# A change to a kernel

A Trainium2 kernel in Tile for eight cores. Each change is traced through the code before it is run; then its result is given, and at the end why.

## The inputs

From the reference program:

~~~python
D_MODEL = 2048
BATCH = 1
SEQ = 256
DEPTH = 2
RET_HEADS = 8
RET_QK_DIM = D_MODEL // 16
RET_V_DIM = 2 * RET_QK_DIM
RET_QK_WIDTH = RET_HEADS * RET_QK_DIM
RET_V_WIDTH = RET_HEADS * RET_V_DIM
RET_CHUNK = 128
RET_ROT_BASE = 10000.0
SWA_HEAD_DIM = 64
SWA_Q_HEADS = D_MODEL // SWA_HEAD_DIM
SWA_KV_HEADS = 8
SWA_Q_WIDTH = SWA_Q_HEADS * SWA_HEAD_DIM
SWA_KV_WIDTH = SWA_KV_HEADS * SWA_HEAD_DIM
SWA_WINDOW = 128
SWA_BLOCK = 128
IN_SPLITS = (RET_QK_WIDTH, RET_QK_WIDTH, RET_V_WIDTH, RET_V_WIDTH,
             SWA_Q_WIDTH, SWA_KV_WIDTH, SWA_KV_WIDTH, SWA_Q_WIDTH,
             D_MODEL, D_MODEL)
IN_WIDTH = sum(IN_SPLITS)
EPS = 1e-6
kernel_name = "hybrid_retention_swa_sink_adaln"
_drawn_inputs = setup_float32
def setup_float32(seed: int = 0) -> dict:
    key = jax.random.key(0)
    ks = jax.random.split(key, 14)
    d = D_MODEL
    f32 = jnp.float32
    nrm = lambda k, shape: jax.random.normal(k, shape, f32)
    return {
        "x": nrm(ks[0], (BATCH, SEQ, d)),
        "c": nrm(ks[1], (BATCH, d)),
        "norm_w": 1.0 + 0.02 * nrm(ks[2], (DEPTH, d)),
        "ada_w": nrm(ks[3], (DEPTH, d, 3 * d)) * (0.5 * d ** -0.5),
        "ada_b": 0.01 * nrm(ks[4], (DEPTH, 3 * d)),
        "w_in": nrm(ks[5], (DEPTH, d, IN_WIDTH)) * (d ** -0.5),
        "ret_gn_w": 1.0 + 0.02 * nrm(ks[6], (DEPTH, RET_V_WIDTH)),
        "attn_sinks": nrm(ks[7], (DEPTH, SWA_Q_HEADS)),
        "w_ret_o": nrm(ks[8], (DEPTH, RET_V_WIDTH, d)) * (RET_V_WIDTH ** -0.5),
        "w_swa_o": nrm(ks[9], (DEPTH, SWA_Q_WIDTH, d)) * (SWA_Q_WIDTH ** -0.5),
        "w_out": nrm(ks[10], (DEPTH, d, d)) * (d ** -0.5),
        "final_norm_w": 1.0 + 0.02 * nrm(ks[11], (d,)),
    }
def setup_float32(seed=0):
    import zlib
    import numpy as np
    out = dict(_drawn_inputs(seed))
    spreads = {}
    factors = {'norm_w': 8.0, 'ada_b': 7.167, 'ret_gn_w': 8.0, 'attn_sinks': 8.0, 'final_norm_w': 2.909}
    for name, (base, spread) in spreads.items():
        noise = np.random.default_rng([zlib.crc32(name.encode()), seed]).standard_normal(out[name].shape)
        drawn = base * np.exp(spread * noise) if base else spread * noise
        out[name] = __import__('jax').numpy.asarray(drawn.astype(out[name].dtype))
    for name, factor in factors.items():
        out[name] = (out[name] * factor).astype(out[name].dtype)
    return out
def setup_inputs():
    return {k: jnp.asarray(v).astype(jnp.bfloat16) for k, v in setup_float32(0).items()}
~~~

## The kernel

This version passes the check below. Parts that the changes do not touch are left out, as marked.

~~~python
import numpy as np
import ml_dtypes
import concourse.bass as bass
from concourse import mybir
BF = mybir.dt.bfloat16
HF = mybir.dt.float16
F32 = mybir.dt.float32
ALU = mybir.AluOpType
ACT = mybir.ActivationFunctionType
AX = mybir.AxisListType
D = 2048
EPS = 1e-6
# ... lines 13 to 15 left out
def _tables():
    half = 64
    inv = 1.0 / (10000.0 ** np.linspace(0.0, 1.0, half, dtype=np.float32).astype(np.float64))
    pos = np.arange(256, dtype=np.float64)
    ang = inv[:, None] * pos[None, :]
    cos = np.concatenate([np.cos(ang), np.cos(ang)], 0).astype(np.float32)
    sin = np.concatenate([np.sin(ang), -np.sin(ang)], 0).astype(np.float32)
    rot = np.concatenate([cos, sin], 1)
    h = np.arange(8, dtype=np.float64)
    log_g = np.log1p(-np.exp2(-5.0 - h))
    m = np.arange(128)[:, None]
    n = np.arange(128)[None, :]
    dec = np.zeros((8, 128, 2, 128))
    for i in range(8):
        dec[i, :, 0] = np.exp(log_g[i] * (n + 128 - m))
        dec[i, :, 1] = np.where(n >= m, np.exp(log_g[i] * np.maximum(n - m, 0)), 0.0)
    dec = (dec * 128 ** -0.5 / 64).astype(np.float32).reshape(8 * 128, 256)
    q = np.arange(128)[:, None]
# ... lines 34 to 40 stand in the diff
    PS = bass.MemoryType.PSUM
    groups = [list(range(8))]
    out = outs[0]
    if len(out.shape) == 3:
        out = out[0]
    x = ins["x"][0]
    rot_np, dec_np, mask_np, ident_np = _tables()
    rot_d = nc.inline_tensor(rot_np, name="rot_tab")
# ... lines 49 to 56 stand in the diff
        tc.tile_pool(name="xch", bufs=1) as xp_,
        tc.tile_pool(name="wk", bufs=2) as kp,
        tc.tile_pool(name="psP", bufs=3, space=PS) as psP,
        tc.tile_pool(name="psA", bufs=4, space=PS) as psA,
        tc.tile_pool(name="psM", bufs=1, space=PS) as psM,
    ):
        hist = []
        def load(dst, src):
            i = nc.sync.dma_start(out=dst, in_=src)
            if len(hist) >= WINDOW:
                tc.add_manual_dep(
                    i.ins, hist[-WINDOW].ins.name,
                    mybir.DependencyInfo(mybir.DependencyClass.Sync, mybir.DependencyReason.DATA),
                    reason="load window")
            hist.append(i)
        def load_cols(dst, mat, col0, width, kper=None):
            v = mat.rearrange("(k p) n -> p k n", p=128)
            if kper is None:
                kper = max(1, min(16, 1024 // width))
            for k0 in range(0, 16, kper):
                load(dst[:, k0:k0 + kper, :], v[:, k0:k0 + kper, bass.ds(sp * width + col0, width)])
# ... lines 78 to 83 stand in the diff
            v = vec2d.rearrange("a (r p) -> a r p", p=128)
            for i in range(a):
                nc.scalar.dma_start(out=rows[r0 + 2 * i:r0 + 2 * i + 2, :], in_=v[i, bass.ds(ap_ * 2, 2), :])
        NW, GN, AB, FN = 16, 20, 24, 36
        vec_rows(AB, ins["ada_b"].rearrange("l (t n) -> (l t) n", t=3), 12)
        vec_rows(NW, ins["norm_w"], 4)
        nc.scalar.dma_start(out=xo[:], in_=x.rearrange("(h p) d -> p h d", p=128)[:, :, bass.ds(ap_ * 256, 256)])
        vec_rows(GN, ins["ret_gn_w"], 4)
        vec_rows(FN, ins["final_norm_w"].rearrange("(a n) -> a n", a=1), 2)
        sink_b = cp.tile([128, 2, 4], BF, name="sink_b")
        for l in range(2):
            nc.scalar.dma_start(out=sink_b[:, l, :], in_=ins["attn_sinks"][l:l + 1, bass.ds(ap_ * 4, 4)].broadcast_to([128, 4]))
        ada = ins["ada_w"]
        ada_t = {}
        def load_ada(l, part):
            t = wp.tile([128, 16, 256], BF, name="ada", tag="ada%d" % (part % 2))
            load_cols(t, ada[l], part * D, 256)
            ada_t[l, part] = t
        WA, WG, WM, WO, WS, WX = {}, {}, {}, {}, {}, {}
        def load_A(l):
            w = ins["w_in"][l]
            t = wp.tile([128, 16, 896], BF, name="wA")
            load_cols(t[:, :, 0:128], w, 0, 128)
            load_cols(t[:, :, 128:256], w, 1024, 128)
            load_cols(t[:, :, 256:512], w, 6144, 256)
            load_cols(t[:, :, 512:576], w, 8192, 64)
            load_cols(t[:, :, 576:640], w, 8704, 64)
            load_cols(t[:, :, 640:896], w, 2048, 256)
            WA[l] = t
        def load_G(l):
            w = ins["w_in"][l]
            t = wp.tile([128, 16, 512], BF, name="wG")
            load_cols(t[:, :, 0:256], w, 4096, 256)
            load_cols(t[:, :, 256:512], w, 9216, 256)
            WG[l] = t
        def load_M(l):
            w = ins["w_in"][l]
            t = wp.tile([128, 16, 512], BF, name="wM")
            load_cols(t[:, :, 0:256], w, 11264, 256)
            load_cols(t[:, :, 256:512], w, 13312, 256)
            WM[l] = t
        def load_O(l):
            for dct, nm in ((WO, "w_ret_o"), (WS, "w_swa_o")):
                t = wp.tile([128, 16, 256], BF, name=nm)
                load_cols(t, ins[nm][l], 0, 256)
                dct[l] = t
        def load_X(l):
            t = wp.tile([128, 16, 256], BF, name="wX")
            load_cols(t, ins["w_out"][l], 0, 256)
            WX[l] = t
# ... lines 134 to 141 stand in the diff
        dec = cp.tile([128, 2, 128], F32, name="dec")
        nc.sync.dma_start(out=dec[:], in_=dec_d[bass.ds(sp * 128, 128), :].rearrange("p (a n) -> p a n", a=2))
# ... lines 144 to 167 stand in the diff
        nc.vector.memset(ones_b[:], 1.0)
        sink = cp.tile([128, 2, 4], F32, name="sink")
        nc.vector.tensor_copy(sink[:], sink_b[:])
        kz = []
        for l in range(2):
            t = cp.tile([128, 2, 256], HF, name="kz%d" % l)
            nc.vector.memset(t[:], 0.0)
            kz.append(t)
        crow = cp.tile([64, 128], F32, name="crow")
        nc.scalar.activation(crow[0:16, :], rows[0:16, :], ACT.Tanh, scale=0.5)
        nc.vector.scalar_tensor_tensor(crow[0:16, :], crow[0:16, :], 1.0, rows[0:16, :], ALU.add, ALU.mult)
        chl = cp.tile([64, 128], BF, name="chl")
        nc.vector.memset(chl[:], 0.0)
        nc.vector.tensor_scalar(crow[0:16, :], crow[0:16, :], 0.5, None, ALU.mult)
        nc.vector.tensor_copy(chl[0:16, :], crow[0:16, :])
        nc.vector.tensor_tensor(chl[32:48, :], crow[0:16, :], chl[0:16, :], ALU.subtract)
        ps_c = psM.tile([128, 64], BF, name="ps_c", tag="m")
        nc.tensor.transpose(ps_c[:], chl[:], ident[0:64, 0:64])
        cact = cp.tile([128, 16, 2], BF, name="cact")
        nc.vector.tensor_copy(cact[:].rearrange("p k t -> p t k"), ps_c[:].rearrange("p (t k) -> p t k", t=2)[:, :, 0:16])
        ps_v = psM.tile([128, 64], BF, name="ps_v", tag="m")
# ... lines 189 to 209 stand in the diff
                sem_i[0] += 1
                inc = cc.remote_dma_broadcast_einops(dst, src, remote_sem=s, repeat=pat)
                cc.wait_inc(s, inc, acquire=[dst])
            P3 = "R p c -> S p R c"
            P4 = "R p a c -> S p R a c"
            def matvec(l, part):
                ps = psM.tile([128, 2, 2], F32, name="ps_mod", tag="m")
                t = ada_t[l, part]
                for j in range(2):
                    for k in range(16):
                        nc.tensor.matmul(ps[:, j, :], lhsT=t[:, k, j * 128:(j + 1) * 128], rhs=cact[:, k, :],
                                         start=k == 0, stop=k == 15)
                r = kp.tile([128, 2], F32, name="modr")
                nc.vector.tensor_reduce(r[:], ps[:], AX.X, ALU.add)
                return r
            def bias(l, part):
# ... lines 226 to 242 stand in the diff
                t = cp.tile([128, 2], F32, name="gth%d" % l)
# ... lines 244 to 249 stand in the diff
                sq = kp.tile([128, 2, 128], HF, name="sq")
                nc.scalar.activation(sq[:], xT[l][:, :, hs], ACT.Square)
                ps = psM.tile([128, 1], F32, name="ps_ss", tag="m")
                for j in range(2):
                    nc.tensor.matmul(ps[:], lhsT=sq[:, j, :], rhs=ones_b[:], start=j == 0, stop=j == 1)
                pay = sX[l][h]
                nc.vector.tensor_copy(pay[:, 256:258].bitcast(F32), ps[:])
                if l < 2:
                    for j in range(2):
                        nc.scalar.activation(pay[:, j * 128:(j + 1) * 128], xT[l][:, j, hs], ACT.Copy, scale=scw[l][:, j:j + 1])
                else:
                    fx = kp.tile([128, 2, 128], HF, name="fx", tag="b256")
                    for j in range(2):
                        nc.vector.tensor_scalar(fx[:, j, :], xT[l][:, j, hs], vecs[:, FN + j:FN + j + 1], None, ALU.mult)
                    pt = psA.tile([128, 256], HF, name="pt_f", tag="a")
                    for j in range(2):
                        nc.tensor.transpose(pt[:, j * 128:(j + 1) * 128], fx[:, j, :], ident_h[:])
                    nc.scalar.copy(pay[:, 0:256], pt[:])
                gather(rX[l][h][:].bitcast(F32), pay[:].bitcast(F32), P3)
            ctx = {}
            def stats(l, h):
                r = rX[l][h]
                ms = kp.tile([128, 1], F32, name="ms")
                nc.vector.tensor_reduce(ms[:], r[:, :, 256:258].bitcast(F32).rearrange("p a b -> p (a b)"), AX.X, ALU.add)
                nc.vector.tensor_scalar(ms[:], ms[:], 1.0 / D, EPS, ALU.mult, ALU.add)
                rn = kp.tile([128, 1], F32, name="rn")
                nc.gpsimd.tensor_tensor(rn[:], ms[:], nhalf[:], ALU.pow)
                return ms, rn
            def recv_x(l, h):
                ms, rn = stats(l, h)
                hr = kp.tile([128, 1], F32, name="hr")
                nc.vector.tensor_scalar(hr[:], rn[:], 0.5, None, ALU.mult)
                sd = kp.tile([128, 1], F32, name="sd")
                nc.vector.tensor_tensor(sd[:], ms[:], rn[:], ALU.mult)
                dg = kp.tile([128, 2, 128], F32, name="dg")
                nc.vector.tensor_scalar(dg[:, 0, :], ident_f[:], sd[:], None, ALU.mult)
                nc.vector.tensor_scalar(dg[:, 1, :], ident_f[:], rn[:], None, ALU.mult)
                ps = psM.tile([128, 2, 128], F32, name="ps_bc", tag="m")
                nc.tensor.matmul(ps[:], lhsT=ones_f[:], rhs=dg[:], start=True, stop=True)
                bc = kp.tile([128, 2, 128], F32, name="bc")
                nc.scalar.copy(bc[:], ps[:])
                sbc, rbc = bc[:, 0, :], bc[:, 1, :]
                v = kp.tile([128, 16, 128], HF, name="v", tag="v")
                for k in range(16):
                    nc.vector.scalar_tensor_tensor(
                        v[:, k, :], sbc, rS[l][:, k // 2, (k % 2):(k % 2) + 1],
                        rX[l][h][:, k // 2, (k % 2) * 128:(k % 2) * 128 + 128], ALU.mult, ALU.add)
                rr = kp.tile([128, 2, 128], F32, name="rr")
# ... lines 298 to 356 stand in the diff
                n = h + 1
                ps = psA.tile([128, 2, 128], F32, name="ps_s", tag="a")
                for i in range(n):
# ... lines 360 to 365 stand in the diff
                bn = kp.tile([128, 6], F32, name="bn")
                nc.vector.bn_stats(bn[:], pr[:])
                mv = kp.tile([128, 2], F32, name="mv")
                nc.vector.bn_aggr(mv[:], bn[:])
                g = kp.tile([128, 1], F32, name="g")
                nc.vector.tensor_scalar(g[:], mv[:, 1:2], EPS / 4096, None, ALU.add)
                nc.gpsimd.tensor_tensor(g[:], g[:], nhalf[:], ALU.pow)
                nc.vector.tensor_tensor(g[:], g[:], c["hr"][:], ALU.mult)
                rg = kp.tile([128, 256], F32, name="rg", tag="f256")
# ... lines 375 to 380 stand in the diff
                for j in range(2):
                    o = GN + 2 * l + j
                    nc.scalar.activation(sR[l][h][:, j, :], pt[:, j, :], ACT.Copy, scale=vecs[:, o:o + 1])
                gather(rR[l][h][:], sR[l][h][:], P4)
            def att_swa(l, h):
                c = ctx[l, h]
                nk = 128 * (h + 1)
                k0 = 256 - nk
                mx = kp.tile([128, 4], F32, name="mx")
                pss = []
                for p in range(2):
# ... lines 392 to 398 stand in the diff
                nc.vector.tensor_tensor(mx[:], mx[:], sink[:, l, :], ALU.max)
                nc.vector.tensor_scalar(nm[:], mx[:], -1.0, None, ALU.mult)
                es = kp.tile([128, 4], F32, name="es")
                nc.vector.tensor_tensor(es[:], sink[:, l, :], nm[:], ALU.add)
                nc.scalar.activation(es[:], es[:], ACT.Exp)
                den = kp.tile([128, 4], F32, name="den")
                pb = kp.tile([128, 4, 256], HF, name="pb")
                for hd in range(4):
                    nc.scalar.activation(pb[:, hd, 0:nk], pss[hd // 2][:, hd % 2, 0:nk], ACT.Exp, bias=nm[:, hd:hd + 1],
                                         accum_out=den[:, hd:hd + 1])
# ... lines 409 to 422 stand in the diff
                        nc.tensor.matmul(po[:, hd, :], lhsT=pT[:, hd, b, :], rhs=ctx[l, b]["vv"][:, 0:64], start=b == 0, stop=b == nb - 1)
                ao = kp.tile([128, 4, 64], F32, name="ao", tag="f256")
# ... lines 425 to 435 stand in the diff
                for i, (w, r) in enumerate(((WO[l], rR[l][h]), (WS[l], rA[l][h]))):
                    for t in range(2):
# ... lines 438 to 443 stand in the diff
                gather(rM[l][h][:], sM[l][h][:], P4)
            def wout(l, h):
                hs = slice(h * 128, (h + 1) * 128)
                pw = psP.tile([128, 2, 128], F32, name="pw", tag="p")
                for t in range(2):
# ... lines 449 to 491 stand in the diff
                nc.vector.tensor_scalar(ot[:, 0:4], rX[2][h][:, 0:4, 0:256], rn[:], None, ALU.mult)
                nc.scalar.activation(ot[:, 4:8], rX[2][h][:, 4:8, 0:256], ACT.Copy, scale=rn[:])
                nc.sync.dma_start(out=out[h * 128:(h + 1) * 128, :], in_=ot[:].rearrange("p a b -> p (a b)"))
~~~

## The check

Each version is built for the chip and then run in the instruction-level simulator with its race detector on. The run must end, and the outputs must be finite and agree with the reference within bounds. A version can fail by a data race, a semaphore race, a deadlock, NaN or inf, wrong values, a read of memory that it has not written, or a refusal by the build. The simulator fills memory that was never written with NaN and refuses most reads of bytes that still belong to an earlier tile. Tile gives a tile its slot at its first write; tiles of one tag take their slots in the order in which the code first writes them, while other ready work may be reordered; a deadlock over slots is found when the kernel is built.

## Change 1, to the kernel above

~~~diff
--- before.py
+++ after.py
@@ -34,7 +34,7 @@
     k = np.arange(256)[None, :]
     dist = q + 128 - k
     mask = np.where((dist >= 0) & (dist < 128), 0.0, -1e30).astype(ml_dtypes.bfloat16)
-    ident = np.eye(128, dtype=np.float32)
+    ident = np.eye(128).astype(ml_dtypes.bfloat16)
     return rot, dec, mask, ident
 def kernel(tc, ins, outs):
     nc = tc.nc
@@ -49,8 +49,6 @@
     dec_d = nc.inline_tensor(dec_np, name="dec_tab")
     mask_d = nc.inline_tensor(mask_np, name="mask_tab")
     ident_d = nc.inline_tensor(ident_np, name="ident_tab")
-    sp = nc.sync.partition_id()
-    ap_ = nc.scalar.partition_id()
     with (
         tc.tile_pool(name="wt", bufs=1) as wp,
         tc.tile_pool(name="cst", bufs=1) as cp,
@@ -78,6 +76,15 @@
         rows = cp.tile([64, 128], BF, name="rows")
         nc.vector.memset(rows[:], 0.0)
         nc.scalar.dma_start(out=rows[0:16, :], in_=ins["c"].rearrange("a (k p) -> (a k) p", p=128))
+        ident = cp.tile([128, 128], BF, name="ident")
+        nc.sync.dma_start(out=ident[:], in_=ident_d[:, :])
+        xn = wp.tile([128, 2, 2048], BF, name="xn", tag="w_swa_o")
+        xv = x.rearrange("(h p) d -> p h d", p=128)
+        for h in range(2):
+            for q in range(2):
+                load(xn[:, h, q * 1024:(q + 1) * 1024], xv[:, h, q * 1024:(q + 1) * 1024])
+        sp = nc.sync.partition_id()
+        ap_ = nc.scalar.partition_id()
         xo = cp.tile([128, 2, 256], BF, name="xo")
         def vec_rows(r0, vec2d, n_rows):
             a = vec2d.shape[0]
@@ -134,8 +141,6 @@
         SH, SC, GT = 0, 1, 2
         load_ada(0, SC)
         load_ada(0, SH)
-        ident_f = cp.tile([128, 128], F32, name="ident_f")
-        nc.sync.dma_start(out=ident_f[:], in_=ident_d[:, :])
         rot = cp.tile([128, 512], F32, name="rot")
         nc.sync.dma_start(out=rot[:], in_=rot_d[:, :])
         load_A(0)
@@ -144,24 +149,30 @@
         mask = cp.tile([128, 256], BF, name="mask")
         nc.sync.dma_start(out=mask[:], in_=mask_d[:, :])
         load_G(0)
-        load_M(0)
-        load_O(0)
-        load_ada(0, GT)
-        load_X(0)
-        load_ada(1, SC)
-        load_ada(1, SH)
-        load_A(1)
-        load_G(1)
-        load_M(1)
-        load_O(1)
-        load_ada(1, GT)
-        load_X(1)
-        ident = cp.tile([128, 128], BF, name="ident")
-        nc.vector.tensor_copy(ident[:], ident_f[:])
+        t0 = wp.tile([128, 16, 256], F32, name="t0", tag="wM")
+        u0 = wp.tile([128, 16, 256], HF, name="u0", tag="ada1")
+        junk = wp.tile([128, 2048], BF, name="junk", tag="wX")
+        def late_loads():
+            load_M(0)
+            load_O(0)
+            load_ada(0, GT)
+            load_X(0)
+            load_ada(1, SC)
+            load_ada(1, SH)
+            load_A(1)
+            load_G(1)
+            load_M(1)
+            load_O(1)
+            load_ada(1, GT)
+            load_X(1)
+        ident_f = cp.tile([128, 128], F32, name="ident_f")
+        nc.vector.tensor_copy(ident_f[:], ident[:])
         ident_h = cp.tile([128, 128], HF, name="ident_h")
-        nc.vector.tensor_copy(ident_h[:], ident_f[:])
+        nc.vector.tensor_copy(ident_h[:], ident[:])
         ones_f = cp.tile([128, 128], F32, name="ones_f")
         nc.vector.memset(ones_f[:], 1.0)
+        half_f = cp.tile([128, 1], F32, name="half_f")
+        nc.vector.memset(half_f[:], 0.5)
         nhalf = cp.tile([128, 1], F32, name="nhalf")
         nc.vector.memset(nhalf[:], -0.5)
         ones_b = cp.tile([128, 1], HF, name="ones_b")
@@ -189,21 +200,21 @@
         nc.tensor.transpose(ps_v[:], rows[:], ident[0:64, 0:64])
         vecs = cp.tile([128, 64], F32, name="vecs")
         nc.vector.tensor_copy(vecs[:], ps_v[:])
-        rX = [[xp_.tile([128, 8, 258], HF, name="rX%d%d" % (l, h)) for h in range(2)] for l in range(2)]
+        rX = [[xp_.tile([128, 8, 258], HF, name="rX%d%d" % (l, h)) for h in range(2)] for l in range(1)]
         rR = [[xp_.tile([128, 8, 2, 128], HF, name="rR%d%d" % (l, h)) for h in range(2)] for l in range(1)]
         rA = [[xp_.tile([128, 8, 2, 128], HF, name="rA%d%d" % (l, h)) for h in range(2)] for l in range(1)]
         rM = [[xp_.tile([128, 8, 2, 128], HF, name="rM%d%d" % (l, h)) for h in range(2)] for l in range(1)]
-        rS = [xp_.tile([128, 8, 2], F32, name="rS%d" % l) for l in range(2)]
+        rS = [xp_.tile([128, 8, 4 - 2 * l], F32, name="rS%d" % l) for l in range(2)]
         sX = [[xp_.tile([128, 258], HF, name="sX%d%d" % (l, h)) for h in range(2)] for l in range(3)]
         sR = [[xp_.tile([128, 2, 128], HF, name="sR%d%d" % (l, h)) for h in range(2)] for l in range(1)] * 2
         sA = [[xp_.tile([128, 2, 128], HF, name="sA%d%d" % (l, h)) for h in range(2)] for l in range(1)] * 2
         sM = [[xp_.tile([128, 2, 128], HF, name="sM%d%d" % (l, h)) for h in range(2)] for l in range(1)] * 2
-        sS = [xp_.tile([128, 2], F32, name="sS%d" % l) for l in range(2)]
+        sS = [xp_.tile([128, 4 - 2 * l], F32, name="sS%d" % l) for l in range(2)]
         flat = lambda g: [t for r in g for t in (r if isinstance(r, list) else [r])]
         shared = [t[:] for t in flat(rX) + flat(rR) + flat(rA) + flat(rM) + rS]
-        rX.append(rX[0])
+        rX = rX * 3
         rR, rA, rM = rR * 2, rA * 2, rM * 2
-        with tc.collective(replica_groups=groups, shared_outs=shared, sems=6 + 12 + 2) as cc:
+        with tc.collective(replica_groups=groups, shared_outs=shared, sems=4 + 12 + 2) as cc:
             sem_i = [0]
             def gather(dst, src, pat):
                 s = cc.sems[sem_i[0]]
@@ -226,17 +237,17 @@
                 o = AB + (l * 3 + part) * 2
                 return vecs[:, o:o + 2]
             scw = {}
-            shall = {}
             gth = {}
             def mod_scale(l):
                 ps = matvec(l, SC)
                 t = cp.tile([128, 2], F32, name="scw%d" % l)
                 nc.vector.scalar_tensor_tensor(t[:], ps[:], 1.0, bias(l, SC), ALU.add, ALU.add)
-                nc.vector.tensor_tensor(t[:], t[:], vecs[:, NW + 2 * l:NW + 2 * l + 2], ALU.mult)
+                o = sS[l][:, 0:2] if l == 0 else t[:]
+                nc.vector.tensor_tensor(o, t[:], vecs[:, NW + 2 * l:NW + 2 * l + 2], ALU.mult)
                 scw[l] = t
             def mod_shift(l):
                 ps = matvec(l, SH)
-                nc.vector.tensor_tensor(sS[l][:], ps[:], bias(l, SH), ALU.add)
+                nc.vector.tensor_tensor(sS[l][:, 2 - 2 * l:4 - 2 * l], ps[:], bias(l, SH), ALU.add)
                 gather(rS[l][:], sS[l][:], P3)
             def mod_gate(l):
                 ps = matvec(l, GT)
@@ -244,6 +255,27 @@
                 nc.vector.tensor_tensor(t[:], ps[:], bias(l, GT), ALU.add)
                 nc.vector.tensor_scalar(t[:], t[:], 0.5, None, ALU.mult)
                 gth[l] = t
+            clock = [0.0]
+            bgs = []
+            def run(gen):
+                for dt in gen:
+                    clock[0] += dt
+                    for b in list(bgs):
+                        while b[1] <= clock[0]:
+                            try:
+                                b[1] = max(b[1], clock[0]) + next(b[0])
+                            except StopIteration:
+                                bgs.remove(b)
+                                break
+            def back(gen, delay=0.0):
+                bgs.append([gen, clock[0] + delay])
+            def flush():
+                while bgs:
+                    for b in list(bgs):
+                        try:
+                            next(b[0])
+                        except StopIteration:
+                            bgs.remove(b)
             xT = [cp.tile([128, 2, 256], F32, name="xT%d" % l) for l in range(3)]
             def send_x(l, h):
                 hs = slice(h * 128, (h + 1) * 128)
@@ -298,59 +330,97 @@
                 hs = slice(h * 128, (h + 1) * 128)
                 nc.vector.tensor_tensor(rr[:, 0, :], rot[:, hs], rbc, ALU.mult)
                 nc.vector.tensor_tensor(rr[:, 1, :], rot[:, 256 + h * 128:256 + (h + 1) * 128], rbc, ALU.mult)
-                ctx[l, h] = dict(v=v, rn=rn, hr=hr, rbc=rbc, rr=rr)
-            def proj_qv(l, h):
-                c = ctx[l, h]
-                v = c["v"]
+                ctx[l, h] = dict(v=lambda k, v=v: v[:, k, :], rn=rn, hr=hr, rbc=rbc, rr=(rr[:, 0, :], rr[:, 1, :]))
+            bc2 = lambda t: t.unsqueeze(1).broadcast_to([t.shape[0], 2, 128])
+            def proj_qv(l, order):
                 w = WA[l]
-                pq = psP.tile([128, 4, 128], F32, name="pq", tag="p")
-                for t in range(4):
+                for piece, h in order:
+                    c = ctx[l, h]
+                    v = c["v"]
+                    hs = slice(h * 128, (h + 1) * 128)
+                    rr, rbc = c["rr"], c["rbc"]
+                    if piece == 0:
+                        c["pq"] = psP.tile([128, 4, 128], F32, name="pq", tag="p")
+                    if piece == 4:
+                        c["pk"] = psP.tile([128, 512], F32, name="pk", tag="p")
+                    pq = c["pq"]
                     for k in range(16):
-                        nc.tensor.matmul(pq[:, t, :], lhsT=w[:, k, t * 128:(t + 1) * 128], rhs=v[:, k, :],
-                                         start=k == 0, stop=k == 15)
-                pk = psP.tile([128, 512], F32, name="pk", tag="p")
-                for k in range(16):
-                    nc.tensor.matmul(pk[:, 0:128], lhsT=w[:, k, 512:640], rhs=v[:, k, :], start=k == 0, stop=k == 15)
-                for k in range(16):
-                    nc.tensor.matmul(pk[:, 128:448], lhsT=v[:, k, :], rhs=w[:, k, 576:896], start=k == 0, stop=k == 15)
-                rr, rbc = c["rr"], c["rbc"]
-                a = kp.tile([128, 2, 128], F32, name="rot_a")
-                b = kp.tile([128, 2, 128], F32, name="rot_b")
-                bc2 = lambda t: t.unsqueeze(1).broadcast_to([t.shape[0], 2, 128])
-                nc.vector.tensor_tensor(a[:], pq[:, 0:2, :], bc2(rr[:, 0, :]), ALU.mult)
-                nc.vector.tensor_tensor(b[0:64], pq[64:128, 0:2, :], bc2(rr[64:128, 1, :]), ALU.mult)
-                nc.vector.tensor_tensor(b[64:128], pq[0:64, 0:2, :], bc2(rr[0:64, 1, :]), ALU.mult)
-                qk = cp.tile([128, 2, 128], HF, name="qk%d%d" % (l, h))
-                nc.vector.tensor_tensor(qk[:], a[:], b[:], ALU.add)
-                qs = kp.tile([128, 2, 128], HF, name="qs")
-                nc.vector.tensor_tensor(qs[:], pq[:, 2:4, :], bc2(rbc), ALU.mult)
-                hs = slice(h * 128, (h + 1) * 128)
-                nc.vector.scalar_tensor_tensor(kz[l][0:64, 0, hs], pk[0:64, 0:128], 0.125, rbc[0:64], ALU.mult, ALU.mult)
-                nc.vector.scalar_tensor_tensor(kz[l][64:128, 1, hs], pk[0:64, 0:128], 0.125, rbc[0:64], ALU.mult, ALU.mult)
-                vv = cp.tile([128, 320], HF, name="vv%d%d" % (l, h))
-                nc.scalar.activation(vv[:], pk[:, 128:448], ACT.Copy, scale=c["rn"][:])
-                c.update(qk=qk, qs=qs, vv=vv)
-            def proj_g(l, h):
-                c = ctx[l, h]
-                pg = psP.tile([128, 512], F32, name="pg", tag="p")
-                for k in range(16):
-                    nc.tensor.matmul(pg[:], lhsT=c["v"][:, k, :], rhs=WG[l][:, k, :], start=k == 0, stop=k == 15)
-                t = kp.tile([128, 512], F32, name="tg", tag="f512")
-                nc.scalar.activation(t[:], pg[:], ACT.Tanh, scale=c["hr"][:])
-                sg = kp.tile([128, 512], HF, name="sg")
-                nc.vector.scalar_tensor_tensor(sg[:], t[:], 1.0, pg[:], ALU.add, ALU.mult)
-                c["sg"] = sg
+                        if piece < 4:
+                            nc.tensor.matmul(pq[:, piece, :], lhsT=w[:, k, piece * 128:(piece + 1) * 128], rhs=v(k),
+                                             start=k == 0, stop=k == 15)
+                        elif piece == 4:
+                            nc.tensor.matmul(c["pk"][:, 0:128], lhsT=w[:, k, 512:640], rhs=v(k), start=k == 0, stop=k == 15)
+                        else:
+                            nc.tensor.matmul(c["pk"][:, 128:448], lhsT=v(k), rhs=w[:, k, 576:896], start=k == 0, stop=k == 15)
+                        if k % 4 == 3:
+                            yield 0.264 if piece < 5 else 0.66
+                    if piece == 1:
+                        a = kp.tile([128, 2, 128], F32, name="rot_a")
+                        b = kp.tile([128, 2, 128], F32, name="rot_b")
+                        nc.vector.tensor_tensor(a[:], pq[:, 0:2, :], bc2(rr[0]), ALU.mult)
+                        nc.vector.tensor_tensor(b[0:64], pq[64:128, 0:2, :], bc2(rr[1][64:128]), ALU.mult)
+                        nc.vector.tensor_tensor(b[64:128], pq[0:64, 0:2, :], bc2(rr[1][0:64]), ALU.mult)
+                        qk = cp.tile([128, 2, 128], HF, name="qk%d%d" % (l, h))
+                        nc.vector.tensor_tensor(qk[:], a[:], b[:], ALU.add)
+                        c["qk"] = qk
+                    elif piece == 3:
+                        if l == 0:
+                            hi = kp.tile([128, 2, 128], HF, name="qs")
+                            qs = kp.tile([128, 4, 128], HF, name="qhl", tag="v")
+                            nc.scalar.copy(hi[:], pq[:, 2:4, :])
+                            for e in range(2):
+                                er = slice(e * 64, e * 64 + 64)
+                                nc.vector.tensor_copy(qs[0:64, e::2, :], hi[er])
+                                nc.vector.tensor_tensor(qs[64:128, e::2, :], pq[er, 2:4, :], hi[er], ALU.subtract)
+                        else:
+                            qs = kp.tile([128, 2, 128], HF, name="qs")
+                            nc.vector.tensor_tensor(qs[:], pq[:, 2:4, :], bc2(rbc), ALU.mult)
+                        c["qs"] = qs
+                    elif piece == 4:
+                        pk = c["pk"]
+                        if l == 0:
+                            nc.scalar.activation(kz[l][0:64, 0, hs], pk[0:64, 0:128], ACT.Copy, scale=0.125)
+                            nc.scalar.activation(kz[l][64:128, 0, hs], pk[0:64, 0:128], ACT.Copy, scale=0.125)
+                            nc.vector.scalar_tensor_tensor(kz[l][0:64, 1, hs], pk[0:64, 0:128], 0.125, kz[l][0:64, 0, hs], ALU.mult, ALU.subtract)
+                            nc.vector.tensor_copy(kz[l][64:128, 1, hs], kz[l][0:64, 1, hs])
+                        else:
+                            nc.vector.scalar_tensor_tensor(kz[l][0:64, 0, hs], pk[0:64, 0:128], 0.125, rbc[0:64], ALU.mult, ALU.mult)
+                            nc.vector.scalar_tensor_tensor(kz[l][64:128, 1, hs], pk[0:64, 0:128], 0.125, rbc[0:64], ALU.mult, ALU.mult)
+                    elif piece == 5:
+                        vv = cp.tile([128, 320], HF, name="vv%d%d" % (l, h))
+                        nc.scalar.activation(vv[:], c["pk"][:, 128:448], ACT.Copy, scale=c["rn"][:])
+                        c["vv"] = vv
+            def proj_g(l, order):
+                for g, h in order:
+                    c = ctx[l, h]
+                    if g == 0:
+                        c["pg"] = psP.tile([128, 512], F32, name="pg", tag="p")
+                        c["sg"] = kp.tile([128, 512], HF, name="sg")
+                    pg = c["pg"]
+                    cs = slice(g * 256, (g + 1) * 256)
+                    for k in range(16):
+                        nc.tensor.matmul(pg[:, cs], lhsT=c["v"](k), rhs=WG[l][:, k, cs], start=k == 0, stop=k == 15)
+                        if k % 4 == 3:
+                            yield 0.528
+                    t = kp.tile([128, 256], F32, name="tg", tag="f256")
+                    nc.scalar.activation(t[:], pg[:, cs], ACT.Tanh, scale=c["hr"][:])
+                    nc.vector.scalar_tensor_tensor(c["sg"][:, cs], t[:], 1.0, pg[:, cs], ALU.add, ALU.mult)
             def proj_m(l, h):
                 c = ctx[l, h]
                 pm = psP.tile([128, 4, 128], F32, name="pm", tag="p")
                 for t in range(4):
                     for k in range(16):
-                        nc.tensor.matmul(pm[:, t, :], lhsT=WM[l][:, k, t * 128:(t + 1) * 128], rhs=c["v"][:, k, :],
+                        nc.tensor.matmul(pm[:, t, :], lhsT=WM[l][:, k, t * 128:(t + 1) * 128], rhs=c["v"](k),
                                          start=k == 0, stop=k == 15)
-                z = kp.tile([128, 4, 128], F32, name="zm", tag="f512")
-                nc.vector.tensor_tensor(z[:], pm[:], c["rbc"].unsqueeze(1).broadcast_to([128, 4, 128]), ALU.mult)
+                        if k % 4 == 3:
+                            yield 0.264
                 tm = kp.tile([128, 4, 128], HF, name="tm")
-                nc.scalar.activation(tm[:], z[:], ACT.Tanh, scale=0.5)
+                if l == 0:
+                    nc.scalar.activation(tm[:], pm[:], ACT.Tanh, scale=0.5)
+                else:
+                    z = kp.tile([128, 4, 128], F32, name="zm", tag="f512")
+                    nc.vector.tensor_tensor(z[:], pm[:], c["rbc"].unsqueeze(1).broadcast_to([128, 4, 128]), ALU.mult)
+                    nc.scalar.activation(tm[:], z[:], ACT.Tanh, scale=0.5)
                 c["tm"] = tm
             def att_ret(l, h):
                 c = ctx[l, h]
@@ -360,6 +430,7 @@
                     nc.tensor.matmul(ps[:, 2 - n + i, :], lhsT=ctx[l, i]["qk"][:, 1, :], rhs=c["qk"][:, 0, :], start=True, stop=True)
                 st = kp.tile([128, 2, 128], HF, name="st")
                 nc.vector.tensor_tensor(st[:, 2 - n:, :], ps[:, 2 - n:, :], dec[:, 2 - n:, :], ALU.mult)
+                yield 0.9
                 pr = psA.tile([128, 256], F32, name="pr", tag="a")
                 for i in range(n):
                     nc.tensor.matmul(pr[:], lhsT=st[:, 2 - n + i, :], rhs=ctx[l, i]["vv"][:, 64:320], start=i == 0, stop=i == n - 1)
@@ -375,6 +446,7 @@
                 nc.vector.tensor_scalar(rg[:], pr[:], mv[:, 0:1], g[:], ALU.subtract, ALU.mult)
                 ro = kp.tile([128, 256], HF, name="ro", tag="b256")
                 nc.vector.tensor_tensor(ro[:], rg[:], c["sg"][:, 0:256], ALU.mult)
+                yield 3.0
                 pt = psA.tile([128, 2, 128], HF, name="pt_r", tag="a")
                 for j in range(2):
                     nc.tensor.transpose(pt[:, j, :], ro[:, j * 128:(j + 1) * 128], ident_h[:])
@@ -392,7 +464,13 @@
                     ps = psA.tile([128, 2, 256], F32, name="ps_w", tag="a")
                     nc.tensor.matmul(ps[:, :, 0:nk], lhsT=ident[:], rhs=mask[:, k0:].unsqueeze(1).broadcast_to([128, 2, nk]),
                                      start=True, stop=False)
-                    nc.tensor.matmul(ps[:, :, 0:nk], lhsT=c["qs"][:, p, :], rhs=kz[l][:, :, 0:nk], start=False, stop=True)
+                    if l == 0:
+                        for e in range(2):
+                            for i in range(2):
+                                nc.tensor.matmul(ps[:, e, 0:nk], lhsT=c["qs"][:, 2 * p + e, :], rhs=kz[l][:, i, 0:nk],
+                                                 start=False, stop=i == 1 and e == 1)
+                    else:
+                        nc.tensor.matmul(ps[:, :, 0:nk], lhsT=c["qs"][:, p, :], rhs=kz[l][:, :, 0:nk], start=False, stop=True)
                     nc.vector.tensor_reduce(mx[:, 2 * p:2 * p + 2], ps[:, :, 0:nk], AX.X, ALU.max)
                     pss.append(ps)
                 nm = kp.tile([128, 4], F32, name="nm")
@@ -409,14 +487,18 @@
                 nc.vector.tensor_tensor(den[:], den[:], es[:], ALU.add)
                 nc.vector.reciprocal(den[:], den[:])
                 nc.vector.tensor_scalar(den[:], den[:], c["hr"][:], None, ALU.mult)
+                yield 4.0
                 pt = psA.tile([128, 4, 2, 128], HF, name="pt_p", tag="a")
                 nb = h + 1
                 for hd in range(4):
                     for b in range(nb):
                         nc.tensor.transpose(pt[:, hd, b, :], pb[:, hd, b * 128:(b + 1) * 128], ident_h[:])
+                    if hd < 3:
+                        yield 0.4
                 pT = kp.tile([128, 4, 2, 128], HF, name="pT")
                 nc.vector.tensor_copy(pT[:, 0:2, 0:nb, :], pt[:, 0:2, 0:nb, :])
                 nc.scalar.copy(pT[:, 2:4, 0:nb, :], pt[:, 2:4, 0:nb, :])
+                yield 0.9
                 po = psA.tile([128, 4, 64], F32, name="po", tag="a")
                 for hd in range(4):
                     for b in range(nb):
@@ -425,11 +507,16 @@
                 nc.vector.tensor_tensor(ao[:], po[:], den[:].unsqueeze(2).broadcast_to([128, 4, 64]), ALU.mult)
                 ag = kp.tile([128, 256], HF, name="ag", tag="b256")
                 nc.vector.tensor_tensor(ag[:], ao[:].rearrange("p a b -> p (a b)"), c["sg"][:, 256:512], ALU.mult)
+                yield 1.2
                 pa = psA.tile([128, 2, 128], HF, name="pt_a", tag="a")
                 for j in range(2):
                     nc.tensor.transpose(pa[:, j, :], ag[:, j * 128:(j + 1) * 128], ident_h[:])
                 nc.scalar.copy(sA[l][h][:], pa[:])
                 gather(rA[l][h][:], sA[l][h][:], P4)
+            def att(l, h):
+                yield from att_ret(l, h)
+                yield 0.3
+                yield from att_swa(l, h)
             def oproj(l, h):
                 c = ctx[l, h]
                 po = psP.tile([128, 4, 128], F32, name="po2", tag="p")
@@ -438,6 +525,8 @@
                         for k in range(16):
                             nc.tensor.matmul(po[:, 2 * i + t, :], lhsT=w[:, k, t * 128:(t + 1) * 128], rhs=r[:, k // 2, k % 2, :],
                                              start=k == 0, stop=k == 15)
+                            if k % 4 == 3:
+                                yield 0.264
                 a = kp.tile([128, 4, 128], F32, name="mga", tag="f512")
                 nc.vector.scalar_tensor_tensor(a[:], c["tm"][:], 1.0, po[:], ALU.add, ALU.mult)
                 nc.vector.tensor_tensor(sM[l][h][:], a[:, 0:2, :], a[:, 2:4, :], ALU.add)
@@ -449,43 +538,79 @@
                     for k in range(16):
                         nc.tensor.matmul(pw[:, t, :], lhsT=WX[l][:, k, t * 128:(t + 1) * 128], rhs=rM[l][h][:, k // 2, k % 2, :],
                                          start=k == 0, stop=k == 15)
+                        if k % 4 == 3:
+                            yield 0.264
                 for t in range(2):
                     nc.vector.scalar_tensor_tensor(xT[l + 1][:, t, hs], pw[:, t, :], gth[l][:, t:t + 1], xT[l][:, t, hs], ALU.mult, ALU.add)
+            from contextlib import ExitStack
+            stack = ExitStack()
+            stack.enter_context(tc.manual_schedule(engines={mybir.EngineType.PE}))
+            ms = cp.tile([128, 2], F32, name="ms0")
+            for h in range(2):
+                nc.scalar.activation(junk[:], xn[:, h, :], ACT.Square, accum_out=ms[:, h:h + 1])
+            nc.vector.tensor_scalar(ms[:], ms[:], 1.0 / D, EPS, ALU.mult, ALU.add)
+            rn0 = cp.tile([128, 2], F32, name="rn0")
+            nc.gpsimd.tensor_tensor(rn0[:], ms[:], nhalf[:].broadcast_to([128, 2]), ALU.pow)
+            dg = kp.tile([128, 2, 128], F32, name="dg")
+            for h in range(2):
+                nc.vector.tensor_scalar(dg[:, h, :], ident_f[:], rn0[:, h:h + 1], None, ALU.mult)
+            pxs = [psA.tile([128, 4, 2, 128], BF, name="px", tag="a") for g in range(4)]
+            for h in range(2):
+                for k in range(16):
+                    nc.tensor.transpose(pxs[k // 4][:, k % 4, h, :], xn[:, h, k * 128:(k + 1) * 128], ident[:])
+            ps = psM.tile([128, 2, 128], F32, name="ps_bc", tag="m")
+            nc.tensor.matmul(ps[:], lhsT=ones_f[:], rhs=dg[:], start=True, stop=True)
+            bc = kp.tile([128, 2, 128], F32, name="bc")
+            nc.scalar.copy(bc[:], ps[:])
+            for g in range(4):
+                nc.vector.tensor_tensor(t0[:, 4 * g:4 * g + 4, :], pxs[g][:].rearrange("p k h n -> p k (h n)"),
+                                        bc[:].rearrange("p h n -> p (h n)").unsqueeze(1).broadcast_to([128, 4, 256]), ALU.mult)
+            mod_scale(0)
+            mod_shift(0)
+            for k in range(16):
+                r = rS[0][:, k // 2, :]
+                if k % 2:
+                    nc.vector.tensor_scalar(u0[:, k, :], t0[:, k, :], r[:, 1:2], r[:, 3:4], ALU.mult, ALU.add)
+                else:
+                    nc.scalar.activation(u0[:, k, :], t0[:, k, :], ACT.Identity, scale=r[:, 0:1], bias=r[:, 2:3])
+            late_loads()
             px = psA.tile([128, 2, 2, 128], BF, name="px", tag="a")
             for j in range(2):
                 for h in range(2):
                     nc.tensor.transpose(px[:, j, h, :], xo[:, h, j * 128:(j + 1) * 128], ident[:])
             nc.vector.tensor_copy(xT[0][:].rearrange("p j (h n) -> p j h n", h=2), px[:])
-            mod_scale(0)
-            send_x(0, 0)
-            send_x(0, 1)
-            mod_shift(0)
+            for h in range(2):
+                hs = slice(h * 128, (h + 1) * 128)
+                ctx[0, h] = dict(v=lambda k, hs=hs: u0[:, k, hs], rn=ones_f[:, 0:1], hr=half_f, rbc=ones_f[:],
+                                 rr=(rot[:, hs], rot[:, 256 + h * 128:256 + (h + 1) * 128]))
+            qv_order = ([(p, h) for p in range(6) for h in range(2)],
+                        [(0, 0), (1, 0), (2, 0), (3, 0), (0, 1), (1, 1), (2, 1), (3, 1), (4, 0), (5, 0), (4, 1), (5, 1)])
+            g_order = ([(0, 0), (0, 1), (1, 0), (1, 1)], [(0, 0), (1, 0), (0, 1), (1, 1)])
             for l in range(2):
-                recv_x(l, 0)
-                recv_x(l, 1)
-                proj_qv(l, 0)
-                proj_qv(l, 1)
-                proj_g(l, 0)
-                att_ret(l, 0)
-                att_swa(l, 0)
-                proj_g(l, 1)
-                att_ret(l, 1)
-                att_swa(l, 1)
-                proj_m(l, 0)
-                proj_m(l, 1)
-                if l == 0:
-                    mod_gate(0)
-                oproj(l, 0)
-                oproj(l, 1)
+                if l == 1:
+                    recv_x(l, 1)
+                run(proj_qv(l, qv_order[l]))
+                g = proj_g(l, g_order[l])
+                back(att(l, 0), 2.5)
+                run(g)
+                back(att(l, 1), 0)
+                run(proj_m(l, 0))
+                run(proj_m(l, 1))
+                mod_gate(l)
+                flush()
+                run(oproj(l, 0))
+                run(oproj(l, 1))
                 if l == 0:
                     mod_scale(1)
+                run(wout(l, 0))
+                send_x(l + 1, 0)
+                if l == 0:
                     mod_shift(1)
-                else:
-                    mod_gate(1)
-                wout(l, 0)
-                send_x(l + 1, 0)
-                wout(l, 1)
+                run(wout(l, 1))
                 send_x(l + 1, 1)
+                if l == 0:
+                    recv_x(1, 0)
+            stack.close()
             for h in range(2):
                 _, rn = stats(2, h)
                 ot = kp.tile([128, 8, 256], BF, name="ot", tag="v")
~~~

### Trace

1. Hunks in order.
   - Identity table becomes bf16.
   - `sp`/`ap_` move below the pools. `ident` is loaded directly. `xn` (8192 B, tag `w_swa_o`) is loaded through `load`.
   - `t0` takes tag `wM`, `u0` tag `ada1`, `junk` tag `wX`. Later weight loads go into `late_loads`; `half_f` is new.
   - `rX` shrinks to one layer's pair, reused three times. `rS`/`sS` are `4 - 2 * l` wide. `sems` is 18.
   - `mod_scale`/`mod_shift` write columns of `sS`.
   - `run`/`back`/`flush` interleave generators.
   - `proj_qv` and `proj_g` run in pieces, with a high/low split of SWA q and k at l=0.
   - `att_ret`, `att_swa`, `proj_m`, `oproj` and `wout` gain yields.
   - The body computes layer 0's normalised input locally from `xn`, with PE under `manual_schedule`.

2. Shared tags, each with one buffer. `xn` is 2·2048·2 = 8192 B and `w_swa_o` is 16·256·2 = 8192. `t0` is 16·256·4 = 16384 and `wM` is 16·512·2 = 16384. `u0` is 8192, as `ada1`; `junk` is 4096 in 8192. The `wk` newcomers `qhl` (1024 B, tag `v`) and `tg` (tag `f256`) fit existing slots. Two `rX` tiles (4128 B each) go away. Space shrinks.

3. Could first-write order on these tags form a cycle with the sync queue? `ada1`: `load_ada(0, SC)`, then `u0`, then `load_ada(1, SC)`. `u0` is written after `mod_scale(0)` has read the weights, and `late_loads()` follows that loop.
   - `load_M(0)` waits on the `u0` computation reading `t0`. `load_O(0)` waits on the `xn` transposes and Squares, `load_ada(0, GT)` on `mod_shift(0)`, `load_X(0)` on `junk`.
   - `load_ada(1, SC)` waits on `proj_m(0,1)`, whose `WM[0]` was queued earlier. `load_ada(1, SH)` waits on `mod_gate(0)`, whose weights were queued earlier.
   - `load_A(1)` through `load_O(1)` wait on layer-0 work up to `oproj(0)`. `load_ada(1, GT)` waits on `mod_shift(1)`, and `load_X(1)` on `wout(0,1)`.

   Every wait names work that needs only earlier loads. No cycle.

4. PSUM: 3+4+1 = 8 banks. Each first `px` is 4·2·128·2 = 2048 B, so four fill `psA`. The fifth (`xo`) waits for the `t0` multiplies; they need `bc`, whose matmul precedes it in PE order. `psM` tiles are each read by DVE or ACT before the next. At l=0 `proj_qv` opens `pq0`, `pq1`, `pk0`; `pk1` needs `pq0`, whose last readers are piece 3's, coded before piece 4. No PE wait looks forward.

5. Does background attention read `sg` before the code writes it? With `back(att(l, 0), 2.5)` and yields of 0.528, the first resume is at yield 5 (2.64), after piece (0,0)'s tail wrote `sg[:, 0:256]` for h=0. It emits `ps_s` and is next due at 3.54. Yield 7 (3.696) emits `ro`, reading only columns 0:256. It is next due at 6.696, so yield 13 (6.864) transposes and gathers; due 7.164, yield 14 (7.392) emits the scores. The next due time is 11.392, past the end of `run(g)` at 8.448, so `ag` reads 256:512 after piece (1,0). At l=1 the order finishes h=0 first. `att(l, 1)` starts after all pieces. Closed by that arithmetic.

6. Could two live generators exhaust `psA`, or a two-buffer tag? Across a yield each holds at most one `psA` tile (`pt_p`, over the 0.4 yields): `ps_s` is read before `yield 0.9`, `pr` before 3.0, both `ps_w` before 4.0. That is two of four held. `st`, `pb`, `den`, `pT` are one per generator; `ro` frees its `b256` slot before `ag` asks. Both `qhl` hold tag `v` until attention ends, and `recv_x(1, 0)` comes after `flush()`.

7. Accumulation. In `pq`, `pk`, `pg` each 16-step group finishes before another starts in that bank; the Trainium skill's PSUM page says `first_mm` clears bits, not data, so finished columns survive. Interleaved work is in other banks. DVE reading `pq[:, 0:2]` before PE writes piece 2 shares a bank, but Tile serialises same-bank accesses of two engines within a tensor. In `ps_w` the mask matmul starts both halves, then four matmuls add. The e=0 half never gets `stop`; the PSUM page says `last_mm` has no observable effect and permits a synchronised read mid-group. How strictly the builder treats `stop` is unseen.

8. The split. `qs[0:64, e::2]` takes `hi[er]`, shape [64,2,128], heads e and e+2; rows 64:128 take the residual. `kz` slot 0 has the k high part in both halves and slot 1 the residual in both. Summing i=0,1 gives (hi+lo)·(khi+klo). All 128 rows for `hs` are written before h's scores. The subtract has one PSUM and one SBUF input, and the SBUF page's operand forms hold.

9. Layer-0 algebra. `t0` = x·rn0, and `u0` multiplies by `r[:, k%2]` and adds `r[:, 2 + k%2]`; block k belongs to rank k//2, column k%2. `sS[0][:, 0:2]` holds (1+scale)·norm, 2:4 the shift, both before the gather. `rn`=1, `hr`=0.5 and the plain `rot` halves replace the folded factors. `scw[0]` lacks the norm weight, but `send_x` is called only with 1 and 2. At l=1 `sS` columns are 0:2 and `recv_x` indexes 0 or 1. `accum_out` is F32. The bf16 transposes write bf16; the bc product has one PSUM input.

10. Semaphores: `rS` 2, `send_x` for l=1,2 and two halves 4, `rR`/`rA`/`rM` 12: 18 = `4 + 12 + 2`. Every core runs the same deterministic interleaving, so indices agree.

11. Can `send_x(2, h)` land in a peer's `rX` still holding layer 1? A sender needs `wout(1, h)`, which needs every peer's `rM[1][h]`. A peer sends that only after products of its `v` and `rr`, so after `stats` and all sixteen reads of `rX`. Ordered by the data chain. `rR`, `rA`: attention at l=1 needs `rX` from each peer, sent after `wout(0, h)`, which follows both `oproj(0, ·)` in PE order. `rM`: layer-1 sends need layer-1 `rR[1][h]`, after `rX(1, h)`, itself formed from `wout(0, h)`, the last reader. Ordered.

12. New names: `ident` is loaded before `ident_f`, `ident_h` and the transposes. `sp` is set before `load_cols` runs. `load` uses neither id. The `rX` bytes are first read after their gather's `wait_inc`. `rn0` uses GpSimd on SBUF only.

13. No fault was found. The riskiest new access is the third use of the single `rX` pair, closed by `gather(rM[l][h][:], sM[l][h][:], P4)`, which follows the layer-1 reads. What remains open is builder strictness on `stop` and on the strided slice, plus lines not printed. The forecast is a pass.

Verdict before the run: it passes the check (chance of passing: 80 in 100).

### Result

The version passed the check.

## Why change 1 passed

A near version deadlocked:

~~~text
concourse.bass_interp.DeadlockException: Deadlock detected!
Tile sg_734 (needed by I-753, InstTensorScalarPtr from kernel.py::407) is waiting for a slot of tag 'sg' (without tag= or offset=, a tile's tag is its name) of pool 'wk' (bufs=2); all of that tag's slots are held by qhl_626, qhl_649.
Tile ada_428 (needed by I-429, InstDMACopy from kernel.py::63) is waiting for a slot of tag 'ada1' of pool 'wt' (bufs=1); all of that tag's slots are held by u0_186.
Tile tg_790 (needed by I-791, InstActivation from kernel.py::406) is waiting for a slot of tag 'f256' of pool 'wk' (bufs=2); all of that tag's slots are held by rg_782, tg_751.
[cut]
~~~

From that version to this one:

~~~diff
--- before.py
+++ after.py
@@ -367,5 +367,5 @@
                         if l == 0:
                             hi = kp.tile([128, 2, 128], HF, name="qs")
-                            qs = kp.tile([128, 4, 128], HF, name="qhl", tag="sg")
+                            qs = kp.tile([128, 4, 128], HF, name="qhl", tag="v")
                             nc.scalar.copy(hi[:], pq[:, 2:4, :])
                             for e in range(2):
~~~

What the near version broke was the slot for the new split query tile, `qs = kp.tile([128, 4, 128], HF, name="qhl", tag="v")`. Its last readers are the score matmuls in `att_swa`, before `yield 4.0`. Pool `wk` has two slots per tag, and the two halves take both.

Tag `v` is idle in layer 0, because `ctx[0, h]` reads `u0`. Its next first write is in `recv_x(1, 0)`, after `flush()` has emitted both attentions.

With `tag="sg"` the near version closed a cycle. The message says `sg_734`, needed by I-753, an InstTensorScalarPtr (the `scalar_tensor_tensor` into `c["sg"]`, the first write of that tile), waits while `qhl_626` and `qhl_649` hold all slots. `ro` reads `c["sg"][:, 0:256]`, and the `pt_r` transposes read `ro`. By the yields they come 6.864 after `back(att(l, 0), 2.5)` and the scores 7.392 after it. PE is under `manual_schedule`, so the scores cannot pass the transposes, and only the scores release a `qhl`.

The `ada_428` and `tg_790` waits are likely consequences: `u0` is still to be read by later projections, and `rg_782` and `tg_751` wait for `sg`.

Under a fixed PE order the deciding rule has two parts: a slot is taken at first write, as the check's description states, and is released only after its last access, here the score matmuls' read, as the message's `held by` implies.

The trace in hindsight. The forecast was right. Step 6 decided it, by placing `recv_x(1, 0)` after `flush()`; step 5's clock arithmetic recounts correctly and gives the order that trapped the near version. Step 6 contains one false clause: "both `qhl` hold tag `v` until attention ends". The last readers are the score matmuls before `yield 4.0`, so each is released there; the conclusion stands. Steps 1 and 13 also count three uses of the `rX` pair, which is false: `send_x` is called only with 1 and 2, so the pair is filled twice, and step 11's ordering of the second fill stands. Step 13 ranked reuse of `rX` as the riskiest access, whereas the near run shows the tag of `qhl` as a place that does break. The pass settles step 7's doubt over the missing `stop` on the e=0 half, and step 13's over the strided slice, for the builder and simulator. The version was not run on the chip.

To carry over. When a tile borrows another tile's tag under a fixed PE order, list its last reader and the tag's next first write, and check that no PE instruction ahead of that reader depends on that write.
